# A change to a kernel

A Trainium2 kernel in Tile. Each change is traced through the code before it is run; then its result is given, and at the end why.

## The inputs

From the reference program:

~~~python
D_MODEL = 1024
BATCH = 1
SEQ = 256
DEPTH = 2
N_MIXERS = 2
D_FF = 2816
HG_HEADS = 8
HG_KEY = D_MODEL // HG_HEADS
HG_VAL = D_MODEL // HG_HEADS
HG_CHUNK = 64
FOX_HEADS = 16
FOX_HEAD_DIM = D_MODEL // FOX_HEADS
Q_BLOCK = 128
N_HG_LAYERS = (DEPTH + 1) // 2
N_FOX_LAYERS = DEPTH // 2
EPS = 1e-6
MASK_VALUE = -1e30
MIN_GATE = 1e-30
N_MEM = 256
N_MIXERS_2 = 3
HEAD_DIM = 64
MIX_HEADS = 12
MIX_WIDTH = MIX_HEADS * HEAD_DIM
XA_HEADS = 4
XA_WIDTH = XA_HEADS * HEAD_DIM
OUT_IN = MIX_WIDTH + XA_WIDTH
ROPE_THETA = 500000.0
ROT_DIM = HEAD_DIM // 4
LN_EPS = 1e-5
RMS_EPS = 1e-6
DEEPNORM_ALPHA = (2.0 * DEPTH) ** 0.25
DEEPNORM_BETA = (8.0 * DEPTH) ** -0.25
NSA_KV_HEADS = 4
NSA_GROUP = MIX_HEADS // NSA_KV_HEADS
NSA_KV_WIDTH = NSA_KV_HEADS * HEAD_DIM
CMP_LEN = 32
CMP_STRIDE = 16
CMP_HIDDEN = 128
SEL_BLOCK = 64
SEL_TOPK = 16
WINDOW = 512
NSA_QBLOCK = 32
NSA_IN = MIX_WIDTH + 6 * NSA_KV_WIDTH + 3 * MIX_HEADS + XA_WIDTH
MLA_Q_RANK = 256
MLA_KV_RANK = 128
def setup_inputs(seed=0):
    out = dict(first_inputs(seed))
    for name, value in second_inputs(seed + 1).items():
        if name != "x":
            out[name + "_2"] = value
    return out
def setup_inputs(seed=0):
    import zlib
    import numpy as np
    out = dict(_drawn_inputs(seed))
    spreads = {}
    factors = {'fox_q_norm_g': 6.041,
     'fox_k_norm_g': 5.54,
     'nsa_cmp_pe_2': 7.529,
     'mla_q_norm_2': 8.0,
     'mla_kv_norm_2': 8.0,
     'moe_b_grp_2': 8.0,
     'moe_b_exp_2': 8.0}
    for name, (base, spread) in spreads.items():
        noise = np.random.default_rng([zlib.crc32(name.encode()), seed]).standard_normal(out[name].shape)
        drawn = base * np.exp(spread * noise) if base else spread * noise
        out[name] = __import__('jax').numpy.asarray(drawn.astype(out[name].dtype))
    for name, factor in factors.items():
        out[name] = (out[name] * factor).astype(out[name].dtype)
    return out
~~~

## The kernel

This version passes the check below. Parts that the changes do not touch are left out, as marked.

~~~python
import itertools
import math
from contextlib import ExitStack, contextmanager
import numpy as np
import concourse.bass as bass
import concourse.tile as tile
from concourse import mybir
F32 = mybir.dt.float32
F32R = mybir.dt.float32r
I32 = mybir.dt.int32
U32 = mybir.dt.uint32
AF = mybir.ActivationFunctionType
ALU = mybir.AluOpType
AX = mybir.AxisListType
D = 1024
KD = 8
T = 256
FFC = 11
EPS = 1e-6
ALPHA = (2.0 * 2) ** 0.25
# ... lines 21 to 27 stand in the diff
ALONE = dict(depth=3,tags=("acc","mm"))
def lay_consts():
    cols, off = [], 0
    i = np.arange(128)
    s, t = i[:, None], i[None, :]
    lt = s < t
    def add(name, a):
        nonlocal off
        a = np.asarray(a, np.float32)
        if a.shape[0] < 128:
            a = np.concatenate([a, np.zeros((128 - a.shape[0], a.shape[1]), np.float32)])
        CONSTS[name] = (off, a.shape[1])
        off += a.shape[1]
        cols.append(a)
    add("ident", np.eye(128))
    n = np.arange(15)[None, :]
    add("cmk", np.concatenate([np.where(16 * n + 31 <= i[:, None] + 128 * tt, 0.0, -1e30) for tt in range(2)], 1))
# ... lines 45 to 51 left out
    return dict(consts=np.concatenate(cols, 1), upper=(s <= t).astype(np.float32),
# ... lines 53 to 69 left out
class Net:
    def __init__(self, tc, ctx, ins):
# ... lines 72 to 98 left out
        self.turns = itertools.cycle((0,))
# ... lines 100 to 124 left out
    def probs(self):
        self.prob = {k: self.b8(k, "p") for k in ("p", "pt")}
        self.place = dict(p=0, pt=0)
    def bank(self, tag="mm"):
# ... lines 129 to 134 left out
    def chain(self, seq):
        for prev, ins in zip(seq, seq[1:]):
            self.behind(ins, prev)
    @contextmanager
    def inorder(self):
        n = len(self.traced())
        yield
        self.chain(self.traced()[max(n - 1, 0):])
    def warm(self, n):
        b = self.bank("tr")
        for _ in range(n):
            self.nc.tensor.matmul(b.rearrange("p (k t) -> p k t", k=4), self.one,
                                  self.one[:, None, :].to_broadcast([128, 4, 128]), start=True, stop=True)
# ... lines 148 to 164 left out
    def split(self, src):
        n = src.shape[1]
        u = self.b8("unit", "u", F32R)
        hi, lo = u[:, :n], u[:, 1024:1024 + n]
        self.psplit((hi, lo), src)
        return hi, lo
    def wunits(self, name, nraw, n=1024):
        for _ in range(nraw):
            r = self.raw(name)
            for h in range(0, r.shape[1], n):
                yield self.split(r[:, h:h + n])
    def mm3(self, out, a, b, first, last):
        mm = self.nc.tensor.matmul
        mm(out, a[0], b[0], start=first, stop=False)
        mm(out, a[0], b[1], start=False, stop=False)
        mm(out, a[1], b[0], start=False, stop=last)
# ... lines 181 to 195 left out
    def to_T(self, xs, t, xT, qs=range(2)):
        nc = self.nc
        for q in qs:
            b = self.bank("tr")
            for k in range(4):
                nc.tensor.transpose(b[:, k * 128:(k + 1) * 128],
                                    xs[:, (4 * q + k) * 128:(4 * q + k + 1) * 128], self.ident)
            hi, lo = (v[:, 4 * q:4 * q + 4, t * 128:(t + 1) * 128] for v in xT)
            bv = b.rearrange("p (k t) -> p k t", k=4)
            nc.scalar.copy(hi, bv)
            nc.vector.tensor_tensor(lo, bv, hi.bitcast(F32), op=ALU.subtract)
    def new_xT(self, nm="xT"):
        return Pair([self.b8(nm + c, nm[0], F32R) for c in "ab"])
    def proj_tok(self, bank, xT, us, t, n=512):
        per = us[0][0].shape[1] // n
        for kd in range(KD):
# ... lines 212 to 217 stand in the diff
                     kd == 0, kd == KD - 1)
    def proj_wide(self, bank, xT, u):
        mm, x = self.nc.tensor.matmul, next(iter(xT))
        hi, lo = ([v[:, kd * 128:(kd + 1) * 128] for kd in range(KD)] for v in u)
        for kd in range(KD):
            mm(bank.rearrange("p (s t) -> p s t", s=2), hi[kd], xT.both(kd), start=kd == 0, stop=False,
               skip_group_check=True)
        for kd in range(KD):
            mm(bank[:, :256], lo[kd], x[:, kd, :], start=False, stop=kd == KD - 1, skip_group_check=True)
    def out_proj(self, oT, name, fin, mid=None, at=None):
        acc = [[self.bank("acc") for _ in range(2)] for _ in range(2)]
        us = []
        def part(t, kds):
            for h in range(2):
                for kd in kds:
                    a = [v[:, kd, t * 128:(t + 1) * 128] for v in oT]
                    self.mm3(acc[t][h], a, [v[:, h * 512:(h + 1) * 512] for v in us[kd]], kd == 0, kd == KD - 1)
        for u in self.wunits(name, 4):
            us.append(u)
            kd = len(us) - 1
            if kd == at:
                mid()
            if kd < KD - LAST:
                part(0, [kd])
                part(1, [kd])
        for t in range(2):
            part(t, range(KD - LAST, KD))
# ... lines 245 to 252 left out
    def ffn(self, j, g, ready=False, mem=False):
# ... lines 254 to 256 left out
        xT = self.new_xT()
        for t in range(2):
            self.rms_t(t, g, xT)
        acc = [[self.bank("acc") for _ in range(2)] for _ in range(2)]
        hT, wo = {}, {}
        hh = self.new_xT("oT")
        def hsplit(dst, src):
            nc.scalar.copy(dst[0], src)
            nc.vector.tensor_tensor(dst[1], src, dst[0].bitcast(F32), op=ALU.subtract)
        FT = 0
        def second(t, *cs):
            for h in range(2):
                for c in cs:
                    for f in range(2):
                        self.mm3(acc[t][h], [v[:, f, t * 128:(t + 1) * 128] for v in hT[c]],
                                 [v[:, h * 512:(h + 1) * 512] for v in wo[c][f]], c == 0 and f == 0, c == FFC - 1 and f == 1)
        hs = []
        def turn():
            for t, h in enumerate(hs):
                tb = self.bank("tr")
                for f in range(2):
                    nc.tensor.transpose(tb[:, f * 128:(f + 1) * 128], h[:, f * 128:(f + 1) * 128], self.ident)
                hsplit([v[:, :, t * 128:(t + 1) * 128] for v in hT[0]],
                       tb[:, :256].rearrange("p (f t) -> p f t", f=2))
        for c in range(FFC):
            if mem and c == 2:
                self.mem = [self.w4("mem") for _ in range(2)]
# ... lines 284 to 286 left out
            us = list(self.wunits("ffn_in%d" % j, 2))
            if c == 0:
                for t in range(2):
                    b = self.bank()
                    for kd in range(KD):
                        a = [v[:, kd, t * 128:(t + 1) * 128] for v in xT]
                        w = [v[:, (kd % 2) * 512:(kd % 2) * 512 + 512] for v in us[kd // 2]]
                        self.mm3(b, a, w, kd == 0, kd == KD - 1)
# ... lines 295 to 298 left out
            else:
                for f in range(2):
                    sums = []
                    for s, tag in enumerate(("mm", "tr")):
                        b = self.bank(tag)
                        self.proj_wide(b, xT, us[2 * f + s])
                        w = self.w1("h")
                        nc.scalar.copy(w, b[:, 256:])
# ... lines 307 to 312 left out
                    if c == 1 and f == FT:
                        turn()
# ... lines 315 to 323 left out
            fin(t, acc[t])
    def hgrn(self, gsrc, lb_src, onorm_src):
        nc, ins = self.nc, self.ins
        g = self.brow(gsrc)
        xT = self.new_xT()
        for t in range(2):
            self.rms_t(t, g, xT)
        lb, omlb = self.hg_lb(lb_src)
        masks = self.w2("masks")
        nc.sync.dma_start(masks, ins["masks"])
        mask = lambda m: masks[:, 384 - 128 * (m.bit_length() - 1):][:, :128].bitcast(I32)
        v = self.two("v")
        gg = self.two("gg")
        on = self.w1("onorm")[:, :128]
        nc.sync.dma_start(on, bass.AP(tensor=onorm_src.tensor, offset=onorm_src.offset, ap=[[0, 128], [1, 128]]))
        def vproj(half):
# ... lines 340 to 346 stand in the diff
            F[b4], (Q[b4], K[b4]) = self.w4("F"), self.two("QK")
            for hp in range(2):
# ... lines 349 to 356 stand in the diff
                nc.scalar.activation(k, bz, AF.Sigmoid, scale=-1.0)
                nc.scalar.activation(q, bq, AF.Sigmoid)
                nc.vector.tensor_tensor(q, bq, q, op=ALU.mult)
                for i in range(2):
                    h = b4 * 4 + hp * 2 + i
                    c = slice(i * 256, (i + 1) * 256)
                    nc.vector.tensor_scalar(f[:, c], f[:, c], omlb[:, h:h + 1], lb[:, h:h + 1],
                                            op0=ALU.mult, op1=ALU.add)
                    nc.vector.tensor_scalar(k[:, c], k[:, c], omlb[:, h:h + 1], None, op0=ALU.mult)
                nc.vector.tensor_scalar_max(f, f, 1e-30)
        def levels(b4):
            f, q, k = F[b4], Q[b4], K[b4]
            kv = lambda a, h, s, n: a[:, h * 256 + s:h * 256 + s + n]
            pad = self.b8("S", "p").rearrange("p (i h t) -> p i h t", i=4, h=4)
            for i in range(3):
                S[b4, i] = pad[:, i]
            half = [slice(0, 64), slice(64, 128)]
            def near(t):
                b = self.bank("acc").rearrange("p (h t) -> p h t", h=4)
                for h in range(4):
                    for a in half:
                        nc.tensor.matmul(b[a, h, a], kv(k, h, t * 128 + a.start, 64), kv(q, h, t * 128 + a.start, 64),
# ... lines 379 to 392 stand in the diff
            big = [None, None]
            while m <= 128:
                if m <= 8:
                    for t in range(2):
                        b = near(t)
                        if m < 8:
# ... lines 399 to 404 stand in the diff
                            for a in range(0, 128, 2 * m):
                                nc.tensor.matmul(big[t][a:a + m, h, a + m:a + 2 * m], kv(k, h, t * 128 + a, m),
# ... lines 407 to 418 stand in the diff
                kv4 = k.rearrange("p (n two m) -> p n two m", two=2, m=m)
                tv = tot.rearrange("p (n two) -> p n two", two=2)
                nc.vector.tensor_tensor(qv[:, :, 1, :], qv[:, :, 1, :],
                                        tv[:, :, 0:1].to_broadcast([128, n, m]), op=ALU.mult)
                nc.gpsimd.tensor_tensor(kv4[:, :, 0, :], kv4[:, :, 0, :],
                                        tv[:, :, 1:2].to_broadcast([128, n, m]), op=ALU.mult)
                nt = self.w2("tot")[:, :n]
                nc.gpsimd.tensor_tensor(nt, tv[:, :, 0], tv[:, :, 1], op=ALU.mult)
                tot = nt
                m *= 2
        def attend(b4):
            for t in range(2):
                b = self.bank("acc")
                for h in range(4):
                    hh = slice((b4 * 4 + h) * 128, (b4 * 4 + h + 1) * 128)
                    o = b[:, h * 128:(h + 1) * 128]
                    if t:
                        nc.tensor.matmul(o, S[b4, 2][:, h, :], v[0][:, hh], start=True, stop=False)
                    nc.tensor.matmul(o, S[b4, t][:, h, :], v[t][:, hh], start=not t, stop=True)
                sq = self.w2("osq")
                nc.scalar.activation(sq, b, AF.Square)
                ss = self.wk.tile([128, 4], F32, name="oss", bufs=2)
                nc.vector.reduce_sum(ss, sq.rearrange("p (h v) -> p h v", h=4), axis=AX.X)
                nc.vector.tensor_scalar(ss, ss, 1.0 / 128, EPS, op0=ALU.mult, op1=ALU.add)
                rs = self.wk.tile([128, 4], F32, name="ors", bufs=2)
                nc.gpsimd.tensor_tensor(rs, ss, self.mhalf[:, :4], op=ALU.pow)
                s = slice(b4 * 512, b4 * 512 + 512)
                nc.vector.tensor_tensor(sq.rearrange("p (h v) -> p h v", h=4), b.rearrange("p (h v) -> p h v", h=4),
                                        rs[:, :, None].to_broadcast([128, 4, 128]), op=ALU.mult)
                nc.vector.tensor_tensor(gg[t][:, s], sq, gg[t][:, s], op=ALU.mult)
        def gproj(half):
            us = list(self.wunits("hg_in", 2))
# ... lines 451 to 457 stand in the diff
                nc.gpsimd.tensor_tensor(gg[t][:, s].rearrange("p (h v) -> p h v", h=4),
                                        sg.rearrange("p (h v) -> p h v", h=4),
                                        on[:, None, :].to_broadcast([128, 4, 128]), op=ALU.mult)
# ... lines 461 to 472 stand in the diff
        turn = itertools.cycle(tags)
        units = []
        for g in range(0, len(heads), 4):
            for ti in range(len(terms)):
                for t in range(2):
                    for par in range(2):
                        units.append((g, ti, t, [g + par, g + par + 2]))
        PT, done, banks = {}, {}, {}
        def scores(g, ti, t):
            tm = terms[ti]
            nk = tm["nk"](t)
            b = [self.bank(next(turn))[:, :2 * nk].rearrange("p (h s) -> p h s", s=nk) for _ in range(2)]
            for h in range(4):
                tm["score"](heads[g + h], t, b[h % 2][:, h // 2, :])
            return b
        def A(ti, t, hs, b):
# ... lines 489 to 495 left out
            if tm.get("bias") is not None:
# ... lines 497 to 504 left out
            if tm.get("shift") is None:
# ... lines 506 to 513 left out
            if tm.get("gate") is not None:
# ... lines 515 to 518 left out
        def B(g, ti, t, hs, p):
# ... lines 520 to 527 left out
            (nc.vector.tensor_copy if next(self.turns) else nc.scalar.copy)(pt, tb)
            pv = pt.rearrange("p (h c t) -> p h c t", c=kb, t=128)
            for i, h in enumerate(hs):
                PT[ti, t, h] = pv[:, i]
            done[g, ti, t] = done.get((g, ti, t), 0) + 1
        def C(g, ti, t):
# ... lines 534 to 540 left out
            if pre is not None and last and t == 0:
# ... lines 542 to 557 left out
        for u in units + [None] * depth:
            if u is not None:
                par = u[3][0] % 2
                if not par:
                    sb = dict(enumerate(scores(*u[:3])))
                pend.append((*u, A(*u[1:], sb.pop(par))))
                yield
            if u is None or len(pend) > depth:
                q = pend.pop(0)
                B(*q)
                yield
                if done[q[:3]] == 2:
                    C(*q[:3])
                    yield
    @staticmethod
    def drive(gen, n=None):
        for i in range(10 ** 9 if n is None else n):
            if next(gen, gen) is gen:
                return False
        return True
    def mix(self, main, side, n):
        for _ in main:
            self.drive(side, n)
        self.drive(side)
    def psplit(self, dst, src):
        self.nc.scalar.copy(dst[0], src)
        self.nc.vector.tensor_tensor(dst[1], src, dst[0].bitcast(F32), op=ALU.subtract)
    def fox(self, gsrc, bf, qg, kg):
# ... lines 586 to 588 left out
        xT = self.new_xT()
# ... lines 590 to 592 left out
        for i, src in enumerate((qg, kg)):
# ... lines 594 to 599 left out
        def qk(i, half):
            us = list(self.wunits("fox_in", 2))
            if not i:
                for j, w in enumerate(self.two("qkT")):
                    qkT[j, half] = w.rearrange("p (c t) -> p c t", c=4)
            dst = qkT[i, half]
            def norm(t, b):
# ... lines 607 to 613 left out
                nc.vector.tensor_tensor(sq.rearrange("p (h v) -> p h v", h=8), b.rearrange("p (h v) -> p h v", h=8),
                                        rs[:, :, None].to_broadcast([128, 8, 64]), op=ALU.mult)
                return sq
            def turn(t, sq):
                tb = self.bank("tr")
                for c in range(4):
                    nc.tensor.transpose(tb[:, c * 128:(c + 1) * 128], sq[:, c * 128:(c + 1) * 128], self.ident)
                nc.scalar.activation(dst[:, :, t * 128:(t + 1) * 128], tb.rearrange("p (c t) -> p c t", c=4), AF.Copy,
                                     scale=gain[:, i:i + 1])
            for t in range(2):
                b = self.bank()
                self.proj_tok(b, xT, us, t)
                late.append((turn, t, norm(t, b)))
                yield
# ... lines 628 to 633 left out
        def forget():
            r = self.raw("fox_z")
            u = self.split(r[:, :1024])
            b = self.bank()
            self.proj_feat(b[:, :256], xT, u)
# ... lines 639 to 649 left out
            def turn(c):
                tb = self.bank("tr")
                for t in range(2):
                    nc.tensor.transpose(tb[:, t * 16:(t + 1) * 16], c[:, t * 128:(t + 1) * 128], self.ident[:16, :16])
                nc.vector.tensor_copy(ct, tb[:, :32].rearrange("p (t h) -> p t h", t=2))
            late.append((turn, c))
        def biases(half):
            b1 = [w.rearrange("p (h s) -> p h s", h=4) for w in self.two("cb")]
            m0 = self.w4("cb").rearrange("p (h s) -> p h s", h=8)
            mk = self.c["cm"][:, 128:256][:, None, :].to_broadcast([128, 4, 128])
            for i in range(2):
                src = crow[half * 8 + i * 4:half * 8 + i * 4 + 4]
# ... lines 662 to 666 left out
        def vproj(half):
            us = list(self.wunits("fox_in", 2))
            for t in range(2):
                b = self.bank()
                self.proj_tok(b, xT, us, t)
                v[half, t] = self.w2("v")
                nc.scalar.copy(v[half, t], b)
                yield
        sg = {}
        def gproj(half):
            for c in range(2):
                b = self.bank()
                for i, u in enumerate(self.wunits("fox_in", 1)):
                    self.proj_feat(b[:, i * 256:(i + 1) * 256], xT, u)
                    yield
                sg[half, c] = self.w2("sg").rearrange("p (i t) -> p i t", i=2)
                nc.scalar.activation(sg[half, c], b.rearrange("p (i t) -> p i t", i=2), AF.Sigmoid)
        oT = self.new_xT("oT")
        def attend(half, **kw):
            m0, b1 = biases(half)
            def score(h, t, dst):
                pr = slice((h % 2) * 64, (h % 2) * 64 + 64)
                nc.tensor.matmul(dst, qkT[0, half][pr, h // 2, t * 128:(t + 1) * 128],
                                 qkT[1, half][pr, h // 2, :128 * (t + 1)], start=True, stop=True)
            term = dict(nk=lambda t: 128 * (t + 1), score=score,
                        bias=lambda h, t: b1[h // 4][:, h % 4, :] if t else m0[:, h, :],
                        shift=lambda hs, t: ct[:, t, half * 8 + hs[0]:half * 8 + hs[-1] + 1:2],
                        val=lambda h, c: v[half, c][:, h * 64:(h + 1) * 64])
            def fin(pair, ob):
                c = half * 4 + pair
                w = self.w1("og")
                nc.vector.tensor_tensor(w, ob, sg[half, pair // 2][:, pair % 2, :], op=ALU.mult)
                self.psplit([a[:, c, :] for a in oT], w)
            return self.attention(list(range(8)), [term], fin, **kw)
        FG, FR = (1, 1)
        def main():
            yield from qk(0, 0)
            if FZ == 0:
                forget()
            yield from qk(1, 0)
            if FZ == 1:
                forget()
            yield from vproj(0)
            if FZ == 2:
                forget()
            if not FG:
                yield from gproj(0)
        def main2():
            if FG:
                yield from gproj(0)
            yield from qk(0, 1)
            yield from qk(1, 1)
            yield from vproj(1)
        self.drive(main())
# ... lines 721 to 723 left out
        self.mix(main2(), attend(0), FR)
# ... lines 725 to 727 left out
        S = (0,3)
        side = gproj(1)
        self.drive(side, S[0])
        for i, _ in enumerate(attend(1, **ALONE)):
            if i % S[1] == 0:
                self.drive(side, 1)
        self.out_proj(oT, "fox_out", self.add_x())
    def tables(self, pos):
# ... lines 736 to 750 left out
        big = 1.5 * 2.0 ** 23
# ... lines 752 to 755 left out
        for nm, ph in (("c", 0.25), ("s", 0.0)):
            k, r = W(nm + "k"), self.const.tile([128, 72], F32, name="rt" + nm)
            nc.vector.tensor_scalar(k, ang, 1.0 / (2.0 * math.pi), ph, op0=ALU.mult, op1=ALU.add)
            nc.vector.tensor_scalar(k, k, big, None, op0=ALU.add)
            nc.vector.tensor_scalar(k, k, -big, None, op0=ALU.add)
# ... lines 761 to 769 left out
    def rope(self, dst, src, nh, cs, rows=128):
        nc = self.nc
        r = cs[0].shape[-1]
        c, s_ = (a[:, None, :].to_broadcast([rows, nh, r]) for a in cs)
# ... lines 774 to 782 left out
    def ln_fin(self, gsrc, bsrc, after=None, route=None):
        nc = self.nc
        g, b = self.brow(gsrc), self.brow(bsrc)
        summed = route is None
        eps = 1e-5 / ALPHA ** 2 if summed else 1e-5
        halves = [slice(h * 512, (h + 1) * 512) for h in range(2)]
        def fin(t, banks):
# ... lines 790 to 794 left out
            for h, s in enumerate(halves):
# ... lines 796 to 804 left out
            for h, s in enumerate(halves):
                nc.vector.scalar_tensor_tensor(c[:, s], src[h], mv[:, 0:1], g[:, s], op0=ALU.subtract, op1=ALU.mult)
            if not summed and t:
                with self.inorder():
# ... lines 809 to 811 left out
            for h, s in enumerate(halves):
                nc.vector.scalar_tensor_tensor(x[:, s], c[:, s], rs, b[:, s], op0=ALU.mult, op1=ALU.add)
            for s in halves if after is not None else ():
                after(t, s)
        return fin
    def memory(self):
        mT = self.new_xT("aT")
# ... lines 819 to 821 left out
    def mem_kv(self, i, mT):
# ... lines 823 to 826 left out
        for c, u in enumerate(self.wunits("mem_kv%d" % i, 1)):
            self.proj_feat(b[:, c * 256:(c + 1) * 256], mT, u)
            yield
        nc.scalar.copy(mk, b.rearrange("p (c m) -> p c m", c=2))
        us = list(self.wunits("mem_kv%d" % i, 1))
        for t in range(2):
            b = self.bank()
            self.proj_tok(b[:, :256], mT, us, t, 256)
            nc.scalar.copy(mv[:, t, :], b[:, :256])
            yield
        self.mkv[i] = mk, mv
    def xa_term(self, i, xq):
# ... lines 839 to 843 left out
        return dict(nk=lambda t: 256, score=score, val=lambda h, c: mv[:, c, h * 64:(h + 1) * 64])
    def xq_proj(self, name, xT):
        xq = self.w2("xq").rearrange("p (c m) -> p c m", c=2)
        b = self.bank()
        for c, u in enumerate(self.wunits(name, 1)):
            self.proj_feat(b[:, c * 256:(c + 1) * 256], xT, u)
            yield
        self.nc.scalar.activation(xq, b.rearrange("p (c m) -> p c m", c=2), AF.Copy, scale=0.125)
        self.xq = xq
    def nsa(self, g, b):
# ... lines 854 to 858 left out
        if MF == 2:
            self.drive(self.mem_kv(0, mT))
        xT = self.new_xT()
# ... lines 862 to 865 left out
        if MF != 2:
            self.drive(self.mem_kv(0, mT))
        qT = [w.rearrange("p (c t) -> p c t", c=4) for w in self.two("qT")]
        ksT, kwT = (self.w2("kT").rearrange("p (c t) -> p c t", c=2) for _ in range(2))
        vs, vw = (self.w2("v").rearrange("p (t d) -> p t d", t=2) for _ in range(2))
        X2 = [w.rearrange("p (h t) -> p h t", h=4) for w in self.two("X2")]
        gate = [self.wk.tile([128, 3, 12], F32, name="gate", bufs=2) for _ in range(2)]
# ... lines 873 to 877 left out
        def turn(src, t, dsts):
            tb = self.bank("tr").rearrange("p (c t) -> p c t", c=4)
            n = sum(d.shape[1] for d in dsts)
            for c in range(n):
                nc.tensor.transpose(tb[:, c, :], src[:, c * 128:(c + 1) * 128], self.ident)
            c = 0
            for d in dsts:
                nc.scalar.copy(d, tb[:, c:c + d.shape[1], :])
                c += d.shape[1]
        def cs(t):
            return self.cos[:, t, :8], self.sin[:, t, :8]
        def turn2(src, t, which):
# ... lines 890 to 892 left out
            nc.scalar.copy(X2[which][:64, :, t * 128:(t + 1) * 128], tb[:64])
            lo = 1 if t == 0 else 0
            nc.vector.tensor_copy(X2[which][64:, :, t * 128 - 1 + lo:(t + 1) * 128 - 1], tb[64:, :, lo:])
        def proj():
            for ch in range(5):
                n = 292 if ch == 3 else 512
                us = list(self.wunits("nsa_in%d" % (ch == 3), 2, 2 * n))
                for t in range(2):
                    bk = self.bank()
                    self.proj_tok(bk[:, :n], xT, us, t, n)
# ... lines 903 to 906 left out
                    elif ch < 3:
# ... lines 908 to 910 left out
                        else:
                            nc.scalar.activation(w[:, :256], bk[:, :256], AF.Copy, scale=0.125)
                            nc.scalar.copy(w[:, 256:], bk[:, 256:])
                        wv = w.rearrange("p (h d) -> p h d", d=64)[:, :, :16]
                        self.rope(wv, wv, 8, cs(t))
                        late.append((turn, w, t, [qT[0][:, :, ts]] if ch == 1 else [qT[1][:, :2, ts], ksT[:, :, ts]]))
                    elif ch == 4:
                        w = self.w4("q")[:, :512]
                        nc.scalar.copy(w[:, :256], bk[:, :256])
                        wv = w.rearrange("p (h d) -> p h d", d=64)[:, :4, :16]
                        self.rope(wv, wv, 4, cs(t))
                        late.append((turn, w, t, [kwT[:, :, ts]]))
                        nc.scalar.copy(vw[:, t, :], bk[:, 256:])
                    else:
                        nc.scalar.copy(vs[:, t, :], bk[:, :256])
                        nc.scalar.activation(gate[t], bk[:, 256:292].rearrange("p (b h) -> p b h", b=3), AF.Sigmoid)
                    yield
                    flush(1 - t if ch == 3 else 2)
        def twice(src):
            w = self.w4("q")[:, :512]
            nc.scalar.copy(w.rearrange("p (h c d) -> p h c d", h=4, c=2),
                           src.rearrange("p (h d) -> p h d", h=4)[:, :, None, :].to_broadcast([128, 4, 2, 64]))
            return w
        comp = {}
        def compress():
# ... lines 936 to 951 left out
            for j in range(16):
                for i, (G, w1) in enumerate(Gs):
# ... lines 954 to 957 left out
            yield
            yield
# ... lines 960 to 962 left out
            nc.scalar.copy(hT, tb[:, :60])
            hV = [self.w1("chV")[:, :128].rearrange("p (a n) -> p a n", a=4) for _ in range(2)]
# ... lines 965 to 974 left out
            nc.scalar.copy(kc[:60], b2[:60, :64])
# ... lines 976 to 978 left out
            yield
# ... lines 980 to 997 left out
            for t in range(2):
# ... lines 999 to 1007 left out
                nc.vector.tensor_tensor(W, sb[:, :180].rearrange("p (h n) -> p h n", h=12),
                                        mk[:, None, :].to_broadcast([128, 12, 15]), op=ALU.add)
# ... lines 1010 to 1012 left out
                nc.vector.tensor_tensor(W, W, mx[:, :, None].to_broadcast([128, 12, 15]), op=ALU.subtract)
# ... lines 1014 to 1019 left out
                for par in range(2):
                    nc.vector.tensor_tensor(
                        Pv[:, :, :, par, :], W.rearrange("p (i k b) n -> p i k b n", k=2, b=2)[:, :, :, par, :],
                        sm.rearrange("p (i k b) -> p i k b", k=2, b=2)[:, :, :, par:par + 1].to_broadcast([128, 3, 2, 15]),
                        op=ALU.mult)
                ps.append(P)
                yield
            for k in range(2):
# ... lines 1028 to 1032 left out
                nc.scalar.copy(pt[:96, :256], tb[:96, :256])
                comp["PT"][k] = pt
        def pre(pair, t):
            self.drive(side)
# ... lines 1037 to 1039 left out
        def term(kT, v, br):
# ... lines 1041 to 1048 left out
            return dict(nk=lambda t: 128 * (t + 1), score=score, val=val,
                        bias=lambda h, t: self.c["cm"] if t else self.c["cm"][:, 128:],
                        gate=lambda hs, t: gate[t][:, br, hs[0]:hs[-1] + 1:2])
        def fin(off):
            def f(pair, ob):
                self.psplit([a[:, off + pair, :] for a in oT], ob)
            return f
        kv1 = self.mem_kv(1, mT)
        self.drive(self.xq_proj("nsa_xq", xT))
        oT = self.new_xT("oT")
        xa = self.attention(list(range(4)), [self.xa_term(0, self.xq)], fin(6))
        side = compress()
        main = self.attention(list(range(12)), [term(ksT, vs, 1), term(kwT, vw, 2)], fin(0), pre=pre, **ALONE)
        S = (1,4,2,2,0)
        for i, _ in enumerate(proj()):
            self.drive(xa, S[0])
            if i >= S[1]:
                self.drive(side, 1)
            if i >= 8:
                self.drive(xa)
                self.drive(main, S[4])
        flush()
        for i, _ in enumerate(main):
            if i >= S[2] and (i - S[2]) % S[3] == 0:
                self.drive(side, 1) or self.drive(kv1, 1)
        self.drive(kv1)
        self.out_proj(oT, "out0", self.ln_fin(g, b, route=0))
    def mla(self, g, b):
        nc, ins = self.nc, self.ins
        self.probs()
        xT = self.new_xT()
        with self.inorder():
# ... lines 1081 to 1088 left out
        qT, kT = zip(*[[w.rearrange("p (c t) -> p c t", c=4) for w in self.two("qkT")] for _ in range(3)])
        v = [self.w4("v") for _ in range(2)]
# ... lines 1091 to 1104 left out
        def latent():
            us = list(self.wunits("mla_in", 2, 832))
            for t in range(2):
                bk = self.bank()
                self.proj_tok(bk[:, :416], xT, us, t, 416)
# ... lines 1110 to 1119 left out
                nc.scalar.copy(w[:, 384:416], bk[:, 384:416])
# ... lines 1121 to 1123 left out
                yield
                flush(1)
        def turn(w, t, dst):
            tb = self.bank("tr").rearrange("p (c t) -> p c t", c=4)
            for c in range(4):
                nc.tensor.transpose(tb[:96, c, :], w[:, c * 96:(c + 1) * 96], self.ident)
            nc.scalar.copy(dst[:96, :, t * 128:(t + 1) * 128], tb[:96])
        def heads4(hg, uq, uk):
            for t in range(2):
                ts = slice(t * 128, (t + 1) * 128)
                bq = self.bank()
                for kd in range(2):
                    self.mm3(bq[:, :384], [l[:, kd, ts] for l in lat], [u[:, kd * 384:(kd + 1) * 384] for u in uq],
                             kd == 0, kd == 1)
                w = self.w2("q")
                nc.scalar.activation(w[:, :384], bq[:, :384], AF.Copy, scale=1.0 / math.sqrt(96.0))
                wv = w[:, :384].rearrange("p (h d) -> p h d", h=4)[:, :, 64:]
                self.rope(wv, wv, 4, self.cs_m(t))
                late.append((turn, w, t, qT[hg]))
                bk = self.bank()
                self.mm3(bk[:, :256], [l[:, 2, ts] for l in lat], [u[:, hg * 256:(hg + 1) * 256] for u in uk], True, True)
                k = self.w2("k")
                kv = k[:, :384].rearrange("p (h d) -> p h d", h=4)
                nc.scalar.copy(kv[:, :, :64], bk[:, :256].rearrange("p (h d) -> p h d", h=4))
                nc.vector.tensor_copy(kv[:, :, 64:], kr[:, t:t + 1, :].to_broadcast([128, 4, 32]))
                late.append((turn, k, t, kT[hg]))
                yield
                flush(2)
        def up():
            uv = next(self.wunits("mla_uv", 1, 768))
            for t in range(2):
                ts = slice(t * 128, (t + 1) * 128)
                for h in range(2):
                    bk = self.bank()
                    self.mm3(bk[:, :384], [l[:, 2, ts] for l in lat], [u[:, h * 384:(h + 1) * 384] for u in uv], True, True)
                    nc.scalar.copy(v[t][:, h * 384:(h + 1) * 384], bk[:, :384])
                yield
            uk = next(self.wunits("mla_uk", 1, 768))
            for hg in range(3):
                uq = next(self.wunits("mla_uq", 1, 768))
                yield from heads4(hg, uq, uk)
# ... lines 1165 to 1167 left out
        term = dict(nk=lambda t: 128 * (t + 1), score=score,
                    bias=lambda h, t: self.c["cm"] if t else self.c["cm"][:, 128:],
                    val=lambda h, c: v[c][:, h * 64:(h + 1) * 64])
        def fin(off):
            def f(pair, ob):
                self.psplit([a[:, off + pair, :] for a in oT], ob)
# ... lines 1174 to 1176 left out
        oT = self.new_xT("oT")
        S = (3,6,4,2)
        xa = self.attention(list(range(4)), [self.xa_term(1, self.xq)], fin(6))
        main = self.attention(list(range(12)), [term], fin(0), **ALONE)
        for i, _ in enumerate(up()):
            self.drive(xa, S[0])
            if i >= 6:
                self.drive(xa)
                self.drive(main, S[i - 4])
        flush()
        self.drive(main)
        self.out_proj(oT, "out1", self.ln_fin(g, b, route=1))
# ... lines 1189 to 1192 left out
    def router_loads(self):
        nc = self.nc
        self.wr, self.br, self.bT = [], [], []
        for i in range(2):
            self.wr.append(self.small("w%d" % i, KD, 24))
# ... lines 1198 to 1201 left out
            self.bT.append(self.small("bT%d" % i, KD))
# ... lines 1203 to 1207 left out
    def router(self):
        nc = self.nc
        for i in range(2):
            b = self.bank("tr")
            for k in range(KD):
                nc.tensor.matmul(b[:1, :24], self.bT[i][:, k:k + 1], self.wr[i][:, k, :], start=k == 0, stop=k == KD - 1)
# ... lines 1214 to 1218 left out
    def logits(self, i, t, c, rs):
# ... lines 1220 to 1225 left out
        xT = self.w4("xT").rearrange("p (k t) -> p k t", k=8)
        for q in range(2):
# ... lines 1228 to 1230 left out
            nc.scalar.copy(xT[:, 4 * q:4 * q + 4, :], tb.rearrange("p (k t) -> p k t", k=4))
        for k in range(KD):
            nc.tensor.matmul(self.lb[:, t], xT[:, k, :], self.wr[i][:, k, :], start=k == 0, stop=k == KD - 1)
    def route(self, lg):
        nc = self.nc
        tt, ts, stt = nc.vector.tensor_tensor, nc.vector.tensor_scalar, nc.vector.scalar_tensor_tensor
        over = lambda a, n: a.to_broadcast([128, 2, n])
# ... lines 1238 to 1248 left out
        tt(le.rearrange("p t (g e) -> p t g e", g=4), lg[:, :, 8:].rearrange("p t (g e) -> p t g e", g=4),
           G[:, :, :, None].to_broadcast([128, 2, 4, 4]), op=ALU.add)
# ... lines 1251 to 1256 left out
        for k, e in ((1, e1), (2, e2)):
            tt(e, iota[:, None, :16].to_broadcast([128, 2, 16]), over(sel[:, :, k:k + 1], 16), op=ALU.is_equal)
# ... lines 1259 to 1276 left out
    def moe(self, i, g, b, after=None):
        nc, ins = self.nc, self.ins
        self.fetch(len(RING[i]))
        xs = [self.b8("xs", "o", F32R).rearrange("p (t n) -> p t n", t=2) for _ in range(2)]
        for t in range(2):
            nc.scalar.copy(xs[0][:, t], self.x[t])
# ... lines 1283 to 1291 left out
        acc = [[self.bank("acc") for _ in range(2)] for _ in range(2)]
        n = len(self.traced())
        def residual(t):
            for h in range(2):
                for v in xs:
                    nc.tensor.matmul(acc[t][h], self.eye, v[:, t, h * 512:(h + 1) * 512], start=v is xs[0], stop=False)
# ... lines 1298 to 1306 left out
        def select(d):
            Psel[d] = []
            for t in range(2):
                P = self.w1("P", F32R)
                nc.vector.tensor_tensor(P.rearrange("p (e c) -> p e c", e=4),
                                        self.c["iota"][:, None, 1:].to_broadcast([128, 4, 64]),
                                        rk[:, t, 4 * d:4 * d + 4, None].to_broadcast([128, 4, 64]), op=ALU.is_equal)
                Psel[d].append(P)
            xg[d] = [self.w4("xg").rearrange("p (k c) -> p k c", k=4) for _ in range(2)]
        def gather(d, qs):
            for q in qs:
                bk = self.bank("tr").rearrange("p (k c) -> p k c", k=2)
                for k in range(2):
                    c = slice((2 * q + k) * 128, (2 * q + k + 1) * 128)
                    for v in xs:
                        for t in range(2):
                            nc.tensor.matmul(bk[:, k], v[:, t, c], Psel[d][t], start=v is xs[0] and not t,
                                             stop=v is xs[1] and t == 1)
                (nc.vector.tensor_copy if q % 2 else nc.scalar.copy)(xg[d][q // 2][:, q % 2 * 2:q % 2 * 2 + 2], bk)
        select(0)
        self.chain(self.traced(mybir.EngineType.DVE)[self.first:])
# ... lines 1328 to 1331 left out
        self.chain(self.traced()[n - 1:])
# ... lines 1333 to 1338 left out
        def spots(p):
# ... lines 1340 to 1348 left out
            nc.scalar.copy(PT[p], gb[:, :256])
# ... lines 1350 to 1372 left out
        def turn(p, h):
            tb = self.bank("tr")
            for f in range(4):
                nc.tensor.transpose(tb[:, f * 128:(f + 1) * 128], h[:, f * 128:(f + 1) * 128], self.ident)
            hs[p] = self.w2("hT").rearrange("p (f c) -> p f c", f=4)
            nc.vector.tensor_copy(hs[p], tb.rearrange("p (f c) -> p f c", f=4))
# ... lines 1379 to 1391 left out
        def scatter(t, p, h):
            for y in ys[p, h]:
                nc.tensor.matmul(acc[t][h], PT[p][:, t * 128:(t + 1) * 128], y, start=False, stop=p == 7 and y is ys[p, h][1])
        with self.inorder():
            for p in range(8):
# ... lines 1397 to 1412 left out
                turn(p, h)
# ... lines 1414 to 1424 left out
    def overflow(self, i, ov, acc):
        nc = self.nc
        xT = []
        for t in range(2):
            xT.append(self.w4("xT").rearrange("p (k t) -> p k t", k=8))
            for q in range(2):
# ... lines 1431 to 1434 left out
                nc.scalar.copy(xT[t][:, 4 * q:4 * q + 4, :], tb.rearrange("p (k t) -> p k t", k=4))
# ... lines 1436 to 1439 left out
        with self.tc.For_i(0, 16, 1) as e:
            bk = {}
            for s, nm in enumerate(("moe_g", "moe_u")):
# ... lines 1443 to 1452 left out
            for t in range(2):
# ... lines 1454 to 1461 left out
                nc.scalar.copy(hT[t], tb)
# ... lines 1463 to 1493 left out
def lay_feat(w, c0):
    return w[:, c0:c0 + 128].reshape(KD, 128, 128).transpose(1, 0, 2).reshape(128, 1024)
def lay_rows(w):
    return np.ascontiguousarray(w.reshape(4, 2, 128, D).transpose(0, 2, 1, 3).reshape(4, 128, 2048))
def lay_hg(w):
    r = [lay_tok(w, 2048, 2560)]
    for b4 in range(2):
        for h in range(4 * b4, 4 * b4 + 4):
# ... lines 1502 to 1516 left out
def lay_nsa(w, pe, w1, w2):
# ... lines 1518 to 1522 left out
    return dict(nsa_in0=c([lay_cols(a, 512) for a in r]), nsa_in1=lay_cols(c([vs, gt], 1), 292),
# ... lines 1524 to 1527 left out
def lay_mla(w, uq, ukv):
    kv = ukv.reshape(128, 12, 2, 64)
    return dict(mla_in=lay_cols(w[:, :416], 416), mla_xq=lay_pair(w[:, 416:]),
                mla_uq=np.ascontiguousarray(uq.reshape(2, 128, 3, 384).transpose(2, 1, 0, 3).reshape(3, 128, 768)),
# ... lines 1532 to 1537 left out
def lay_router(wg, bg, we, be):
    w = np.concatenate([wg, np.zeros_like(wg), we], 2).reshape(2, KD, 128, 24).transpose(0, 2, 1, 3)
    return dict(moe_r=np.ascontiguousarray(w), moe_b=np.concatenate([bg, np.full_like(bg, -3e38), be], 1))
def lay_pair(w):
    return np.concatenate([lay_feat(w, 0), lay_feat(w, 128)], 1)[None]
def lay_mem(w):
    v = w[:, 256:].reshape(KD, 128, 256).transpose(1, 0, 2).reshape(1, 128, 2048)
    return np.concatenate([lay_pair(w[:, :256]), v])
def lay_ffn(w_in, w_out):
    w = w_in.reshape(KD, 128, 2, FFC, 256)
    c0 = w[:, :, :, 0].transpose(1, 0, 2, 3).reshape(128, 2, 2048).transpose(1, 0, 2)
    r = w[:, :, :, 1:].reshape(KD, 128, 2, FFC - 1, 2, 128).transpose(3, 4, 1, 2, 0, 5)
# ... lines 1550 to 1552 left out
def chunks(stage):
# ... lines 1554 to 1558 left out
    if stage == "hg":
        at = dict(v0=(0, 2), z0=(2, 6), z1=(6, 10), v1=(10, 12), g0=(12, 14), g1=(14, 16))
        return [("hg_in", i) for w in HG if w in at for i in range(*at[w])] + seq(("hg_out", 4))
# ... lines 1562 to 1573 left out
    r = [(*c, ring[i % len(ring)]) for i, c in enumerate(r)]
    return r
def layout(a):
    a = {n: np.asarray(v) for n, v in a.items()}
    c = np.ascontiguousarray
    d = dict(lay_consts(), x=a["x"][0], norm_g=a["norm_g"], mem=a["mem_2"][0], pos=a["positions_2"])
# ... lines 1580 to 1590 left out
    d.update(mla_qn=a["mla_q_norm_2"], mla_kvn=a["mla_kv_norm_2"], ln_g=a["ln_g_2"], ln_b=a["ln_b_2"],
             ln_bT=a["ln_b_2"][:, 0].reshape(2, KD, 128).transpose(0, 2, 1),
# ... lines 1593 to 1598 left out
def network(tc, out, ins):
    nc = tc.nc
    with ExitStack() as ctx:
# ... lines 1602 to 1607 left out
        with n.inorder():
# ... lines 1609 to 1622 left out
def kernel(**inputs):
    import concourse.bacc as bacc
    from concourse.bass_utils import run_bass_kernel_spmd
# ... lines 1626 to 1634 left out
~~~

## The check

Each version is built for the chip and then run in the instruction-level simulator with its race detector on. The run must end, and the outputs must be finite and agree with the reference within bounds. A version can fail by a data race, a semaphore race, a deadlock, NaN or inf, wrong values, a read of memory that it has not written, or a refusal by the build. The simulator fills memory that was never written with NaN and refuses most reads of bytes that still belong to an earlier tile. Tile gives a tile its slot at its first write; tiles of one tag take their slots in the order in which the code first writes them, while other ready work may be reordered; a deadlock over slots is found when the kernel is built.

## Change 1, to the kernel above

~~~diff
--- before.py
+++ after.py
@@ -21,7 +21,7 @@
 N8, N4, N2, N1 = (dict(r=5, u=5, x=2, o=2, a=4, p=2), 5, 8, 7)
 CONSTS = {}
 RING = ("xxaaarrrrrappuuuuu", "xxarrrrraaappuuuuu")
-HG = "v0 z0 l0 z1 l1 g0 a0 v1 g1 t0 a1".split()
+HG = "v0 z0 z1 g0 v1 g1".split()
 HM = 3
 LAST = 4
 FZ = 1
@@ -212,6 +212,18 @@
             a = [v[:, kd, t * 128:(t + 1) * 128] for v in xT]
             w = [v[:, (kd % per) * n:(kd % per) * n + n] for v in us[kd // per]]
             self.mm3(bank, a, w, kd == 0, kd == KD - 1)
+    def feat(self, bank, xT, u):
+        for kd in range(KD):
+            self.mm3(bank, [v[:, kd * 128:(kd + 1) * 128] for v in u], [v[:, kd, :] for v in xT],
+                     kd == 0, kd == KD - 1)
+            if kd % 4 == 3:
+                yield
+    def tok(self, bank, xT, us, t):
+        for kd in range(KD):
+            self.mm3(bank, [v[:, kd, t * 128:(t + 1) * 128] for v in xT],
+                     [v[:, kd % 2 * 512:kd % 2 * 512 + 512] for v in us[kd // 2]], kd == 0, kd == KD - 1)
+            if kd % 2:
+                yield
     def proj_feat(self, bank, xT, u):
         for kd in range(KD):
             self.mm3(bank, [v[:, kd * 128:(kd + 1) * 128] for v in u], [v[:, kd, :] for v in xT],
@@ -340,7 +352,7 @@
             us = list(self.wunits("hg_in", 2))
             for t in range(2):
                 b = self.bank()
-                self.proj_tok(b, xT, us, t)
+                yield from self.tok(b, xT, us, t)
                 nc.scalar.copy(v[t][:, half * 512:half * 512 + 512], b)
         S, F, Q, K = {}, {}, {}, {}
         def zq(b4):
@@ -349,8 +361,8 @@
                 bz, bq = self.bank(), self.bank()
                 for i in range(2):
                     uz, uq = list(self.wunits("hg_in", 1))
-                    self.proj_feat(bz[:, i * 256:(i + 1) * 256], xT, uz)
-                    self.proj_feat(bq[:, i * 256:(i + 1) * 256], xT, uq)
+                    yield from self.feat(bz[:, i * 256:(i + 1) * 256], xT, uz)
+                    yield from self.feat(bq[:, i * 256:(i + 1) * 256], xT, uq)
                 s = slice(hp * 512, hp * 512 + 512)
                 f, k, q = F[b4][:, s], K[b4][:, s], Q[b4][:, s]
                 nc.scalar.activation(f, bz, AF.Sigmoid)
@@ -379,14 +391,15 @@
                                          start=True, stop=True)
                 return b
             def take(t, m, b):
-                for a in half:
-                    nc.vector.copy_predicated(S[b4, t][a, :, a], mask(m)[a, None, a].to_broadcast([64, 4, 64]), b[a, :, a])
+                nc.vector.copy_predicated(S[b4, t], mask(m)[:, None, :].to_broadcast([128, 4, 128]), b)
             for t in range(2):
+                nc.gpsimd.memset(S[b4, t][64:, :, :64], 0.0)
+                nc.gpsimd.memset(S[b4, t][:64, :, 64:], 0.0)
                 b = near(t)
                 for a in half:
                     nc.vector.tensor_tensor(S[b4, t][a, :, a], b[a, :, a],
                                             self.ident[a, None, a].to_broadcast([64, 4, 64]), op=ALU.mult)
-                nc.gpsimd.memset(S[b4, t][64:, :, :64], 0.0)
+                yield
             nc.vector.tensor_tensor(q, q, f, op=ALU.mult)
             tot = f
             m = 1
@@ -399,6 +412,7 @@
                             take(t, m, b)
                         else:
                             big[t] = b
+                        yield
                 elif m <= 64:
                     for t in range(2):
                         for h in range(4):
@@ -407,12 +421,13 @@
                                                  kv(q, h, t * 128 + a + m, m), start=True, stop=True)
                         if m == 64:
                             take(t, 8, big[t])
-                            nc.scalar.copy(S[b4, t][:64, :, 64:], big[t][:64, :, 64:])
+                        yield
                 else:
                     b = self.bank("acc").rearrange("p (h t) -> p h t", h=4)
                     for h in range(4):
                         nc.tensor.matmul(b[:, h, :], kv(k, h, 0, 128), kv(q, h, 128, 128), start=True, stop=True)
                     nc.scalar.copy(S[b4, 2], b)
+                    yield
                     break
                 n = 1024 // (2 * m)
                 qv = q.rearrange("p (n two m) -> p n two m", two=2, m=m)
@@ -451,7 +466,7 @@
             s = slice(half * 512, half * 512 + 512)
             for t in range(2):
                 b = self.bank()
-                self.proj_tok(b, xT, us, t)
+                yield from self.tok(b, xT, us, t)
                 sg = self.w2("sg")
                 nc.scalar.activation(sg, b, AF.Sigmoid)
                 nc.vector.tensor_tensor(sg, b, sg, op=ALU.mult)
@@ -461,12 +476,18 @@
         def turn(b4):
             for t in range(2):
                 self.to_T(gg[t], t, oT, [b4])
-        fs = dict(v=vproj, z=zq, l=levels, g=gproj, a=attend, t=turn)
-        oT = None
-        for w in HG:
-            if w[0] == "t" and oT is None:
-                oT = self.new_xT("oT")
-            fs[w[0]](int(w[1]))
+        self.drive(vproj(0))
+        self.drive(zq(0))
+        for b4, side in enumerate((zq(1), itertools.chain(gproj(0), vproj(1)))):
+            with self.inorder():
+                for _ in levels(b4):
+                    self.drive(side, 1)
+                self.drive(side)
+        attend(0)
+        self.drive(gproj(1))
+        oT = self.new_xT("oT")
+        turn(0)
+        attend(1)
         self.out_proj(oT, "hg_out", self.add_x(), lambda: turn(1), HM)
     def attention(self, heads, terms, fin, depth=2, pre=None, tags=("acc",)):
         nc = self.nc
~~~

### Trace

1. The diff, hunk by hunk.
- `HG`: drops the words `l`, `a`, `t`; it now feeds only `chunks("hg")`, the order of weight chunks.
- New generators `feat` and `tok`: copies of `proj_feat` and `proj_tok` with `yield`s.
- `vproj`, `zq`, `gproj`: `yield from` these; banks of tag "mm".
- `take`: one `copy_predicated` over the whole `[128, 4, 128]` of `S[b4, t]` and of the "acc" bank `b`, in place of two 64×64 blocks.
- First loop of `levels`: two memsets of `S` ahead of `near(t)`, one new (`[:64, :, 64:]`); a `yield`.
- Further `yield`s in the `m` loop; the ScalarE copy of `big[t][:64, :, 64:]` is removed.
- Driver: `levels(b4)` interleaved with a side generator inside `inorder()`, then `attend`, `gproj(1)`, `turn`.

2. Does the weight order still match? `chunks` keeps `w for w in HG if w in at`. The old list filters to v0 z0 z1 g0 v1 g1, which equals the new list. The driver consumes `vproj(0)`, `zq(0)`, `zq(1)`, `gproj(0)`, `vproj(1)`, `gproj(1)`. The six names line up one for one.

3. Do the generators compute the same sums? `feat` repeats the `mm3` call of `proj_feat`. In `tok`, `us` holds 2 raws × 2 units of 1024 columns, so the old `per` is 1024 // 512 = 2. The new slice `kd % 2 * 512` of `us[kd // 2]` gives kd=0: `us[0][:, 0:512]`, kd=5: `us[2][:, 512:1024]`, kd=7: `us[3][:, 512:1024]`. These are the old operands. Interleaved matmuls go to "acc" banks while the open group sits in an "mm" bank, and two live tiles never share a bank, so no `start=True` of `near` clears the bits of a projection.

4. What does `near(t)` write? `b = self.bank("acc")` is a fresh tile, viewed as `[128, 4, 128]`. The matmuls target `b[a, h, a]` for `a` in `slice(0, 64)` and `slice(64, 128)`. For each h in 0..3 that is partitions 0–63 × columns 0–63 and partitions 64–127 × columns 64–127. Blocks `b[:64, :, 64:]` and `b[64:, :, :64]` receive nothing: 128 × 4 × 64 fp32 elements, half the tile.

5. What does the new `take` read? The line is `nc.vector.copy_predicated(S[b4, t], mask(m)[:, None, :].to_broadcast([128, 4, 128]), b)`. The source operand is all of `b`. The old line read `b[a, :, a]`, exactly the written blocks. The first call comes at b4=0, m=1, t=0: `b = near(t)`, then `if m < 8: take(t, m, b)`. Between allocation and this read only the eight matmuls of step 4 touch `b`.

6. Whose bytes lie in the two unwritten blocks? Tag "acc" has been used before. `ffn` takes four `self.bank("acc")` tiles and `second` writes all 512 columns of each; the stage order in `network` is left out. Inside `levels` itself, two "acc" tiles precede this one, from the first `for t in range(2)` loop, and they too write diagonal blocks only. So the off-diagonal bytes of the m=1 tile were either last written under an earlier tile or never written. Neither memset helps: both target `S` in SBUF, and the Trainium skill, on its page "PSUM — Partial Sum Buffer", states that GpSimd has no access to PSUM. The same page states that a matmul opening a group clears status bits over the bank, not data, so `start=True` in `near` writes none of those bytes.

7. Does the mask spare the read? `mask(1)` is `masks[:, 384:512]`, `mask(2)` is `[:, 256:384]`, `mask(4)` is `[:, 128:256]`, `mask(8)` is `[:, 0:128]`. The lines that build `masks` are left out. A zero mask decides what is written to `S`; the access pattern of the source still names all 128 × 512 elements of `b`. Whether a masked-off element counts as read, the Trainium skill does not say. The check refuses most reads of bytes that still belong to an earlier tile, and the printed operand covers such bytes. This is met at b4=0, m=1, t=0, on every schedule, and again at m=2 and m=4.

8. The last `take`, at m=64, reads all of `big[t]`. `near` at m=8 wrote the diagonal blocks. m=16 and m=32 write `[a:a+m, h, a+m:a+2m]`, inside those blocks. m=64, a=0 writes `[0:64, h, 64:128]`. Block `[64:, :, :64]` is never written, so the read of step 7 recurs here too. The removed `nc.scalar.copy` used to fill `S[b4, t][:64, :, 64:]`; now that block gets its scores only if `mask(8)` is set there. The mask's content is not printed. If it is zero there, the new memset's zeros remain and the values are wrong, but only later than step 7.

9. Are the operands legal? `S` and the mask are both SBUF and both start at partition 0; `b` is the single PSUM input. The memsets write SBUF from GpSimd, on blocks disjoint from the diagonal `tensor_tensor` writes. The full-tile `copy_predicated` after them is a dependency Tile tracks. No refusal shows here.

10. Can the `inorder()` chain deadlock over slots? In `levels(0)` the yields number 2 + 8 + 6 + 1 = 17; `zq(1)` yields 2 × 2 × 2 × 2 = 16 times, so the 17th drive finishes it. `F[1]`, `Q[1]`, `K[1]` are first written while `F[0]`, `Q[0]`, `K[0]` are partly live. `levels(1)` takes a second `self.b8("S", "p")` while `S[0]` is live until `attend(0)`; `N8` has `p=2`, which is enough. `gg` is first written in `gproj(0)`, as before. `zq` holds two "mm" banks, released by their own readers in code order. "acc" holds at most `big[0]`, `big[1]` together, against the four that `out_proj` uses. `sg` from `w2` and `tot` from `w2("tot")` share the `N2` = 8 slots with `masks` and possibly `Q`, `K`; the bodies of `w2`, `two`, `w4` and `bank` are left out, so the count cannot be formed. In the old order `z1` followed `l0` in code and could reuse its slots; now `Q` and `K` of both are live at once. A cycle is possible and not shown.

11. Are later reads fed? `attend(0)` reads `v[t][:, :512]`, `S[0, *]` and `gg[t][:, :512]`, all written before it. `attend(1)` follows `vproj(1)` and `gproj(1)`. `turn(0)` follows `oT = self.new_xT("oT")`. Each name has its writer ahead of it.

12. Weighing. A slot deadlock from step 10 would be found at build and so come first, but the printed counts do not produce one. The widened source of `copy_predicated` reads half a PSUM tile that `near` never wrote, on every schedule, at the first `take`. The wrong-value risk of step 8 comes after it and hangs on an unprinted mask. The forecast is a refused read of PSUM bytes not written under the current tile.

Verdict before the run: it reads memory that it has not written, or goes out of bounds (chance of passing: 14 in 100).

### Result

The version read memory that it had not written, or went out of bounds.

~~~text
RuntimeError: Attempt to read data for psum tensor acc_2107 (id: 68) accessed memory that's potentially conflicting with
  - acc_183 (line 129, 
~~~

## Trying a fix

Steps 5 to 7 found this: acc_2107 (id: 68) is refused against acc_183, line 129, where the message is cut. `take` must read only the diagonal blocks that `near` writes; the m=64 block of step 8 then needs its ScalarE copy, since `take` no longer reaches it.

~~~diff
--- before.py
+++ after.py
@@ -392,5 +392,6 @@
                 return b
             def take(t, m, b):
-                nc.vector.copy_predicated(S[b4, t], mask(m)[:, None, :].to_broadcast([128, 4, 128]), b)
+                for a in half:
+                    nc.vector.copy_predicated(S[b4, t][a, :, a], mask(m)[a, None, a].to_broadcast([64, 4, 64]), b[a, :, a])
             for t in range(2):
                 nc.gpsimd.memset(S[b4, t][64:, :, :64], 0.0)
@@ -422,4 +423,5 @@
                         if m == 64:
                             take(t, 8, big[t])
+                            nc.scalar.copy(S[b4, t][:64, :, 64:], big[t][:64, :, 64:])
                         yield
                 else:
~~~

Every PSUM block read by `take` has been written by `near`, and the block copied at m=64 by that level's matmuls. The values then no longer rest on the off-diagonal part of the mask. The interleaved driver stays. The failing version already reached a read, so its build passed; the few changed VectorE and ScalarE instructions could shift slot reuse under the `inorder()` chain. A fault later in the run could still be hidden, but none shows in the printed lines. Chance of passing: 88 in 100.

The patched version passed the check.

The run confirms that the build, the races and the values hold with both edits, though not on a chip; the restored ScalarE copy was not tested alone. This cures the fault and keeps the interleaved driver, but gives up the single wide `take`. The new memset of `[:64, :, 64:]` is now redundant, as that copy overwrites it. Whole-block matmuls in `near` could keep the wide read, but would rest on the unprinted mask.

## Why change 1 failed

In the simulator, a read of a PSUM tile should name only blocks written under that tile; the check's own text refuses most reads of bytes that still belong to an earlier one. The Trainium skill, "PSUM — Partial Sum Buffer", says that a group-opening matmul clears status bits, not data, so unwritten blocks keep old bytes. Before the change the narrow reads of `b[a, :, a]` protected the same `near`.

On a chip the stale data would reach `S` only where the mask is set; `masks` is not printed, so harm is unclear (not run).

The trace in hindsight. Steps 4 and 5 decided it, by setting the blocks `near` writes against the widened source `b`; step 6 ruled out the memsets. On step 7's doubt, the message fits a checker that counts the full source pattern as read, but with `masks` not printed it does not prove it. It settles step 6's either-or for the bytes that it refuses: they belong to an earlier tile, `acc_183`. Step 10 rested on the left-out `w2`, `two`, `w4` and `bank`; the build found no slot cycle, and the patched version keeps the same driver. Step 8's wrong-value risk rested on the unprinted `masks` and stays open (not run); the patched version restores the ScalarE copy and does not have it.

To carry over. When a change merges per-block reads of a PSUM tile into one wide instruction, list the blocks the matmuls write under that tile and compare them with the new source pattern. Do not rely on a predicate mask to narrow the pattern that the checker counts as read.
